# A change to a kernel

A Trainium2 kernel in Tile. Each change is traced through the code before it is run; then its result is given, and at the end why.

## The inputs

From the reference program:

~~~python
D_MODEL = 1024
BATCH = 1
SEQ = 1024
DEPTH = 2
GRID_W = 64
CTX_LEN = 256
MIX_WIDTH = D_MODEL
F_GROUPS = 4
F_CH = MIX_WIDTH // 2 // F_GROUPS
F_WIDTH = F_GROUPS * F_CH
H_DIFF = 4
DH = MIX_WIDTH // 2 // H_DIFF // 2
DV = 2 * DH
QK_WIDTH = H_DIFF * 2 * DH
ATT_WIDTH = H_DIFF * DV
F0 = 0
Q0 = F0 + F_WIDTH
K0 = Q0 + QK_WIDTH
V0 = K0 + QK_WIDTH
G0 = V0 + ATT_WIDTH
EVEN_IN = G0 + MIX_WIDTH
CONV_WIDTH = MIX_WIDTH
CONV_K = 3
ODD_IN = 4 * CONV_WIDTH
N_EVEN = (DEPTH + 1) // 2
N_ODD = DEPTH // 2
ROPE_BASE = 10000.0
Q_BLOCK = 128
EPS = 1e-6
ATTN_SCALE = DH ** -0.5
kernel_name = "hybrid_fourier_diffattn_shortconv_dit"
_drawn_inputs = setup_inputs
def setup_inputs(seed: int = 0) -> dict:
    key = jax.random.key(seed)
    ks = jax.random.split(key, 20)
    f32 = jnp.float32
    D = D_MODEL
    nrm = lambda k, shape, s: (jax.random.normal(k, shape, f32) * s)
    return {
        "x": nrm(ks[0], (BATCH, SEQ, D), 1.0),
        "c": nrm(ks[1], (BATCH, D), 1.0),
        "ctx": nrm(ks[2], (BATCH, CTX_LEN, D), 1.0),
        "c_ctx": nrm(ks[3], (D,), 1.0),
        "norm_g": 1.0 + nrm(ks[4], (DEPTH, D), 0.02),
        "ada_w": nrm(ks[5], (DEPTH, D, 3 * D), D ** -0.5),
        "ada_b": nrm(ks[6], (DEPTH, 3 * D), 0.01),
        "even_w_in": nrm(ks[7], (N_EVEN, D, EVEN_IN), D ** -0.5),
        "even_q_norm": 1.0 + nrm(ks[8], (N_EVEN, DH), 0.02),
        "even_k_norm": 1.0 + nrm(ks[9], (N_EVEN, DH), 0.02),
        "even_lambda_q1": nrm(ks[10], (N_EVEN, DH), 0.1),
        "even_lambda_k1": nrm(ks[11], (N_EVEN, DH), 0.1),
        "even_lambda_q2": nrm(ks[12], (N_EVEN, DH), 0.1),
        "even_lambda_k2": nrm(ks[13], (N_EVEN, DH), 0.1),
        "even_subln": 1.0 + nrm(ks[14], (N_EVEN, DV), 0.02),
        "even_w_out": nrm(ks[15], (N_EVEN, MIX_WIDTH, D), MIX_WIDTH ** -0.5),
        "odd_w_in": nrm(ks[16], (N_ODD, D, ODD_IN), D ** -0.5),
        "odd_conv_w": nrm(ks[17], (N_ODD, CONV_K, CONV_WIDTH), CONV_K ** -0.5),
        "odd_w_out": nrm(ks[18], (N_ODD, CONV_WIDTH, D), CONV_WIDTH ** -0.5),
    }
def setup_inputs(seed=0):
    import zlib
    import numpy as np
    out = dict(_drawn_inputs(seed))
    spreads = {}
    factors = {'even_q_norm': 8.0,
     'even_k_norm': 8.0,
     'even_lambda_q1': 8.0,
     'even_lambda_q2': 3.592,
     'even_subln': 7.583}
    for name, (base, spread) in spreads.items():
        noise = np.random.default_rng([zlib.crc32(name.encode()), seed]).standard_normal(out[name].shape)
        drawn = base * np.exp(spread * noise) if base else spread * noise
        out[name] = __import__('jax').numpy.asarray(drawn.astype(out[name].dtype))
    for name, factor in factors.items():
        out[name] = (out[name] * factor).astype(out[name].dtype)
    return out
~~~

## The kernel

This version passes the check below. Parts that the changes do not touch are left out, as marked.

~~~python
from contextlib import ExitStack
import numpy as np
import concourse.bass as bass
import concourse.tile as tile
from concourse import mybir
F32 = mybir.dt.float32
F32R = mybir.dt.float32r
AF = mybir.ActivationFunctionType
ALU = mybir.AluOpType
AX = mybir.AxisListType
PSUM = bass.MemoryType.PSUM
ENG = mybir.EngineType
MANUAL = {ENG.PE, ENG.DVE, ENG.Activation, ENG.Pool}
P = 128
D = 1024
DV = 128
T = 1024
TC = 256
KT = 8
NTC = TC // P
NK = NTC + T // P
NKEY = NK * P
NH = 4
EPS = 1e-6
LAM0 = 0.2
NB = 512
POOLK = 256
S_C, S_G, S_B, S_CW, S_SUB, S_QG, S_KG, S_L = 0, 16, 32, 80, 104, 105, 169, 233
S_N = 489
def block_kernel(tc, A):
    nc = tc.nc
    es = ExitStack()
    pools = {}
    def opn(name, side="left", space=None):
        kw = dict(name=name, bufs=1, side=side, reuse_waits="tile")
        if space is not None:
            kw["space"] = space
        cm = tc.tile_pool(**kw)
        pools[name] = (cm, cm.__enter__())
        return pools[name][1]
    def cls(*names):
        for n in names:
            pools.pop(n)[0].__exit__(None, None, None)
    f32 = lambda t: t.bitcast(F32)
    hsl = [slice(0, NB), slice(NB, T)]
    halves = lambda t: [t[:, h] for h in hsl]
    def part(src, o, eng):
        nc.scalar.copy(out=o[:, 0, :], in_=src)
        eng.tensor_tensor(out=o[:, 1, :], in0=src, in1=f32(o[:, 0, :]), op=ALU.subtract)
        return o
    const = opn("const")
    hp = opn("h")
    wp = opn("w")
    pst = opn("pst", space=PSUM)
    acc = opn("acc", space=PSUM)
    adap = opn("ada", "right")
    hcp = opn("hc", "right")
    small = const.tile([P, S_N], F32, name="small")
    nc.sync.dma_start(out=small, in_=A["small"])
    cst = const.tile([P, 2 + P], F32, name="cst")
    nc.sync.dma_start(out=cst, in_=A["cst"])
    sel, ident = cst[:, 0:2], cst[:, 2:2 + P]
    ones = const.tile([P, P], F32, name="ones")
# ... lines 64 to 71 stand in the diff
            t = hp.tile([P, NB], F32, name="xt", tag="h", bufs=33)
            nc.sync.dma_start(out=t, in_=A["xT"][k, :, half * NB:(half + 1) * NB])
            xs[half][k] = t
    cs = const.tile([P, KT, 32], F32, name="cs")
    nc.vector.memset(cs, 0.0)
    nc.scalar.activation(
        out=cs[:, :, 0:2], in_=small[:, S_C:S_C + 16].rearrange("p (k r) -> p k r", r=2), func=AF.Silu)
    shiftc = [const.tile([P, KT, 2], F32, name=f"shift{L}") for L in range(2)]
    sc = [const.tile([P, KT, 2], F32, name=f"sc{L}") for L in range(2)]
    gate = [const.tile([P, KT], F32, name=f"gate{L}") for L in range(2)]
    bias1 = const.tile([P, 2, KT], F32, name="bias1")
    nc.vector.tensor_scalar(
        out=bias1, in0=small[:, S_B:S_B + 48].rearrange("p (l k) -> p l k", l=2)[:, :, 8:16],
        scalar1=1.0, scalar2=None, op0=ALU.add)
    def ada_load(L, j):
        ts = []
        for q in range(2):
            t = adap.tile([P, 4, NB], F32, name="ada_raw", bufs=3)
            nc.sync.dma_start(out=t, in_=A["ada"][L, j, q])
            ts.append(t)
        return ts
    def ada_half(ps, ts, kk):
        for i in range(4):
            nc.tensor.matmul(ps[32 * i:32 * i + 32, :], lhsT=cs[:, i + 4 * kk, :], rhs=ts[kk][:, i, :],
                             start=kk == 0, stop=kk == 1)
    def ada_first(ps, t):
        for i in range(KT):
            nc.tensor.matmul(ps[32 * (i % 4):32 * (i % 4) + 32, :2 * P], lhsT=cs[:, i, :], rhs=t[:, i, :], start=i < 4,
                             stop=i > 3)
    def ada_ev(ps, n=NB):
        ev = post.tile([P, NB], F32, name="ada_ev", tag="o", bufs=4)
        nc.scalar.copy(out=ev[:, :n], in_=ps[:, :n])
        return ev
    def ada_col(L, j, ev, ks=None):
        nb = 2 if ks else 4
        ps2 = pst.tile([P, 8], F32, name="ps_col", tag="t", bufs=2)
        for b in range(nb):
            nc.tensor.matmul(ps2[:, 2 * b:2 * b + 2], lhsT=ev[:, b * P:(b + 1) * P], rhs=sel, start=True, stop=True)
        ada_use(L, j, ps2[:, :2 * nb].rearrange("p (b r) -> p b r", r=2), ks)
    def ada_use(L, j, p3, ks=None):
        n = p3.shape[2]
        bb = S_B + 24 * L
        if j < 4:
            ks = ks or slice(2 * j, 2 * j + 2)
            nk = ks.stop - ks.start
            nc.vector.tensor_tensor(
                out=shiftc[L][:, ks, :n], in0=p3[:, 0:nk, :],
                in1=small[:, bb + ks.start:bb + ks.stop].unsqueeze(2).broadcast_to([P, nk, n]), op=ALU.add)
            nc.vector.tensor_tensor(
                out=sc[L][:, ks, :n], in0=p3[:, nk:2 * nk, :],
                in1=bias1[:, L, ks].unsqueeze(2).broadcast_to([P, nk, n]), op=ALU.add)
            nc.vector.tensor_tensor(
                out=sc[L][:, ks, :n], in0=sc[L][:, ks, :n],
                in1=small[:, S_G + 8 * L + ks.start:S_G + 8 * L + ks.stop].unsqueeze(2).broadcast_to([P, nk, n]),
                op=ALU.mult)
        else:
            ks = slice(4 * (j - 4), 4 * (j - 4) + 4)
            nc.vector.tensor_tensor(
                out=gate[L][:, ks], in0=p3[:, :, 0],
                in1=small[:, bb + 16 + 4 * (j - 4):bb + 16 + 4 * (j - 4) + 4], op=ALU.add)
    wpools = [[wp, 6]]
    wq, W, wsrc = [], [], []
    def wraw():
        if wsrc:
            raw = wp.tile([P, P * KT], F32, name="wraw", bufs=2)
            nc.sync.dma_start(out=raw, in_=wsrc.pop(0))
            wq.append(raw)
    def whalf(raw, w, c, eng):
        nc.scalar.copy(out=w[0][:, c], in_=raw[:, c])
        eng.tensor_tensor(out=w[1][:, c], in0=raw[:, c], in1=f32(w[0][:, c]), op=ALU.subtract)
    def wtiles():
        pool, nhi = wpools[0]
        wpools.append(wpools.pop(0))
        W.append(tuple(pool.tile([P, P * KT], F32R, name=q, bufs=nhi) for q in ("whi", "wlo")))
        return W[-1]
    def wnext(n=1, eng=nc.vector):
        for _ in range(n):
            if not wq:
                return
            whalf(wq.pop(0), wtiles(), slice(0, P * KT), eng)
            wraw()
    def squares_sum(tiles, n, pool):
        a = [pool.tile([P, NB], F32, name="ssq", tag="th", bufs=2) for _ in range(2)]
        def step(k):
            dst = a[k % 2]
            if k < 2:
                nc.scalar.activation(out=dst[:, :n], in_=tiles[k], func=AF.Square)
            else:
                sq = pool.tile([P, NB], F32, name="sq", tag="o", bufs=4)
                nc.scalar.activation(out=sq[:, :n], in_=tiles[k], func=AF.Square)
                nc.vector.tensor_add(out=dst[:, :n], in0=dst[:, :n], in1=sq[:, :n])
            if k == KT - 1:
                nc.vector.tensor_add(out=a[0][:, :n], in0=a[0][:, :n], in1=a[1][:, :n])
        return step, a[0]
    def token_sums(parts, n):
        ps = pst.tile([P, 8], F32, name="ps_ss", tag="t", bufs=2)
        for i in range(n // P):
            for a in parts:
                nc.tensor.matmul(ps[:, i:i + 1], lhsT=a[:, i * P:(i + 1) * P], rhs=ones[:, 0:1],
                                 start=a is parts[0], stop=a is parts[-1])
        return ps
    def rms_diag(ps, n, pool, tag):
        nt = n // P
        rs = const.tile([P, 4], F32, name="rs", bufs=2)
        nc.vector.tensor_scalar(out=rs[:, :nt], in0=ps[:, :nt], scalar1=1.0 / D, scalar2=EPS,
                                op0=ALU.mult, op1=ALU.add)
        nc.gpsimd.tensor_tensor(out=rs[:, :nt], in0=rs[:, :nt], in1=mhalf[:, :nt], op=ALU.pow)
        dg = pool.tile([P, NB], F32, name="dg", tag=tag[0], bufs=tag[1])
        nc.vector.tensor_tensor(out=dg[:, :n].rearrange("p (t q) -> p t q", t=nt),
                                in0=ident.unsqueeze(1).broadcast_to([P, nt, P]),
                                in1=rs[:, :nt].unsqueeze(2).broadcast_to([P, nt, P]), op=ALU.mult)
        return dg
    def ps_rows(dg, n):
        psr = pst.tile([P, NB], F32, name="ps_r", tag="t", bufs=2)
        nc.tensor.matmul(psr[:, :n], lhsT=ones, rhs=dg[:, :n], start=True, stop=True)
        return psr
    def rms_rows(dg, n, pool, tag):
        psr = ps_rows(dg, n)
        r = pool.tile([P, NB], F32, name="r", tag=tag[0], bufs=tag[1])
        nc.scalar.copy(out=r[:, :n], in_=psr[:, :n])
        return r
    def modulated(xs, n, L, ks, col, pool, tag, bufs, eng):
        hs = []
        for k in ks:
            x = xs[k]
            nc.vector.tensor_scalar(out=x, in0=x, scalar1=sc[L][:, k, col:col + 1],
                                    scalar2=shiftc[L][:, k, col:col + 1], op0=ALU.mult, op1=ALU.add)
            hi = pool.tile([P, n], F32R, name="hhi", tag=tag, bufs=bufs)
            nc.scalar.copy(out=hi, in_=x)
            hs.append((hi, pool.tile([P, n], F32R, name="hlo", tag=tag, bufs=bufs)))
        for k, (hi, lo) in zip(ks, hs):
            eng.tensor_tensor(out=lo, in0=xs[k], in1=f32(hi), op=ALU.subtract)
        return hs
    post = opn("post", "right")
    l2 = const.tile([P, 2], F32, name="l2")
    neglam = const.tile([P, 1], F32, name="neglam")
    g08 = const.tile([P, 1], F32, name="g08")
    def lam():
        lw = post.tile([P, 2, 64], F32, name="lw", tag="sqk", bufs=1)
        l4 = small[:, S_L:S_L + 256].rearrange("p (v d) -> p v d", v=4)
        nc.vector.tensor_mul(out=lw, in0=l4[:, 0:4:2, :], in1=l4[:, 1:4:2, :])
        nc.vector.tensor_reduce(out=l2, in_=lw, op=ALU.add, axis=AX.X)
# ... lines 214 to 220 stand in the diff
                            op0=ALU.mult)
    nc.vector.tensor_copy(out=gains[:, 1, :], in_=small[:, S_KG:S_KG + 64])
    kd = tc.dram_tile((2, NH, P, NK, P), F32, name="kd")
    qd = tc.dram_tile((2, NH, P, KT, P), F32, name="qd")
    vd = tc.dram_tile((NH, P, NK, P), F32, name="vd")
    def proj_step(ps, tt, c, k):
        if tt < NTC:
            hh, hl = (a[:, tt * P:(tt + 1) * P] for a in HC[k])
        else:
            half, o = divmod(tt - NTC, 4)
            hh, hl = (a[:, o * P:(o + 1) * P] for a in H[half][k])
        whi, wlo = (w[:, (k % 2) * NB:(k % 2 + 1) * NB] for w in W[4 * c + k // 2])
        nc.tensor.matmul(ps, lhsT=hh, rhs=whi, start=k == 0, stop=False)
        nc.tensor.matmul(ps, lhsT=hl, rhs=whi, start=False, stop=False)
        nc.tensor.matmul(ps, lhsT=hh, rhs=wlo, start=False, stop=k == KT - 1)
    jobs, cols = [], []
    def tick(q=None):
        q = jobs if q is None else q
        if q:
            q.pop(0)()
    def proj_tok(tt, c, at=()):
        ps = acc.tile([P, NB], F32, name="ps_tok", tag="acc", bufs=6)
        for k in range(KT):
            if k in at:
                tick()
            if k == 7:
                tick(cols)
            proj_step(ps, tt, c, k)
        return ps
    def qk_norm(ps):
        sq = post.tile([P, NB], F32, name="sqk", bufs=1)
        nc.scalar.activation(out=sq, in_=ps, func=AF.Square)
        s8 = post.tile([P, 8], F32, name="s8", bufs=2)
        nc.vector.tensor_reduce(out=s8, in_=sq.rearrange("p (a d) -> p a d", d=64), op=ALU.add, axis=AX.X)
        nc.gpsimd.tensor_scalar(out=s8, in0=s8, scalar1=1.0 / 64, scalar2=EPS, op0=ALU.mult, op1=ALU.add)
        nc.gpsimd.tensor_tensor(out=s8, in0=s8, in1=mhalf, op=ALU.pow)
        return s8
    def qk_scaled(ps, s8):
        kn = post.tile([P, NB], F32, name="kn", bufs=2)
        nc.vector.tensor_tensor(out=kn.rearrange("p (a d) -> p a d", d=64), in0=ps.rearrange("p (a d) -> p a d", d=64),
                                in1=s8.unsqueeze(2).broadcast_to([P, 8, 64]), op=ALU.mult)
        return kn
    def qk_a(ps, w, tt, kn=None):
        kn = kn or qk_scaled(ps, qk_norm(ps))
        k3 = kn.rearrange("p (a d) -> p a d", d=64)
        ctx_ = w == 1 and tt < NTC
        if not ctx_:
            t = tt - NTC
            t1, t2 = gt[w]
            o = post.tile([P, NB], F32, name="ko", tag="o", bufs=4)
            o5 = o.rearrange("p (a c s j) -> p a c s j", a=8, c=2, s=2)
            k5 = kn.rearrange("p (a c s j) -> p a c s j", a=8, c=2, s=2)
            g2 = t2[:, t, :].rearrange("p (c s j) -> p c s j", c=2, s=2)
            for s in range(2):
                nc.vector.tensor_tensor(out=o5[:, :, :, s, :], in0=k5[:, :, :, 1 - s, :],
                                        in1=g2[:, :, s, :].unsqueeze(1).broadcast_to([P, 8, 2, 16]), op=ALU.mult)
            nc.vector.tensor_tensor(out=k3, in0=k3, in1=t1[:, t:t + 1, :].broadcast_to([P, 8, 64]), op=ALU.mult)
        od = post.tile([P, NB], F32, name="od", bufs=4)
        if ctx_:
            nc.vector.tensor_tensor(out=od.rearrange("p (a d) -> p a d", d=64), in0=k3, op=ALU.mult,
                                    in1=gains[:, 1:2, :].broadcast_to([P, 8, 64]))
# ... lines 282 to 286 left out
    def qk_t(od, w, tt):
        pt = pst.tile([P, NB], F32, name="ps_t", tag="t", bufs=2)
        for a in range(NH):
            nc.tensor.transpose(pt[:, a * P:(a + 1) * P], od[:, a * P:(a + 1) * P], ident)
        th = post.tile([P, NB], F32R, name="th", tag="th", bufs=2)
        nc.scalar.copy(out=th, in_=pt)
        tl = post.tile([P, NB], F32R, name="tl", tag="tl", bufs=2)
        nc.vector.tensor_sub(out=tl, in0=pt, in1=f32(th))
# ... lines 295 to 301 left out
    H = [[None] * KT for _ in range(2)]
# ... lines 303 to 316 left out
    accs = [acc.tile([P, NB], F32, name="ps_tok", tag="acc", bufs=6) for _ in first]
# ... lines 318 to 320 left out
    def m_scale(x, r, col, *ks):
        for k in ks:
            V.scalar_tensor_tensor(out=x[k], in0=x[k], scalar=sc[0][:, k, col:col + 1], in1=r, op0=ALU.mult,
                                   op1=ALU.mult)
# ... lines 325 to 328 left out
    def m_lo(x, h, col, *ks):
        for k in ks:
            V.scalar_tensor_tensor(out=h[k][1], in0=x[k], scalar=shiftc[0][:, k, col:col + 1], in1=f32(h[k][0]),
                                   op0=ALU.add, op1=ALU.subtract)
# ... lines 333 to 348 left out
    def steps(j, *tiles):
        for i in tiles:
# ... lines 351 to 354 left out
    def ada_ps():
        return pst.tile([P, NB], F32, name="ps_ada", tag="t", bufs=2)
    def rope_gains(w):
        t1 = post.tile([P, KT, 64], F32, name=f"gt1_{w}")
        G.tensor_tensor(out=t1, in0=rope[:, 0], in1=gains[:, w:w + 1, :].broadcast_to([P, KT, 64]), op=ALU.mult)
# ... lines 360 to 363 left out
        for s in range(2):
            for c in range(2):
                G.tensor_tensor(out=o4[:, :, c, s, :], in0=i4[:, :, c, s, :],
                                in1=g4[:, c, 1 - s, :].unsqueeze(1).broadcast_to([P, KT, 16]), op=ALU.mult)
        gt[w] = (t1, t2)
    HA, HB = slice(0, NB), slice(NB, 2 * NB)
# ... lines 370 to 372 left out
    for k in range(5):
        nc.tensor.matmul(accs[-1], lhsT=ones, rhs=xs[0][k], start=True, stop=True)
    ps = token_sums([a0], NB)
# ... lines 376 to 379 left out
    raw, w = wq.pop(0), wtiles()
    whalf(raw, w, HA, G)
    rows = [rms_rows(d0, NB, post, ("tl", 2)), None, None]
    ada_col(0, 0, ev, slice(0, 1))
# ... lines 384 to 391 left out
    ada_col(0, 0, ev, slice(1, 2))
# ... lines 393 to 400 left out
    def ada_next():
        psa = ada_ps()
        a = araw.pop(0)
# ... lines 404 to 406 left out
    def w_split():
        raw, w = wq.pop(0), wtiles()
# ... lines 409 to 469 left out
    qa = [qk_a(accs[0], 1, first[0], kn.pop(0))]
# ... lines 471 to 480 left out
    def ada_m(half, np_=0):
        if half == 0 and adas:
            tag, n = (("o", 4), ("gt1_1", 1), ("gt2_1", 1))[len(adas) % 3 - 2]
            evs.append((*adas.pop(0), post.tile([P, NB], F32, name="ada_sum", tag=tag, bufs=n), alds.pop()))
# ... lines 485 to 489 left out
        for i in range(4):
            k = i + 4 * half
            if i >= 4 - np_:
                nc.scalar.activation(out=ts[half][:, i, :], in_=ts[half][:, i, :], func=AF.Copy, scale=cs[:, k, 0:1])
                G.tensor_tensor(out=s, in0=s, in1=ts[half][:, i, :], op=ALU.add)
            elif k:
                V.scalar_tensor_tensor(out=s, in0=ts[half][:, i, :], scalar=cs[:, k, 0:1], in1=s, op0=ALU.mult,
                                       op1=ALU.add)
            else:
                V.tensor_scalar(out=s, in0=ts[0][:, 0, :], scalar1=cs[:, 0, 0:1], scalar2=None, op0=ALU.mult)
        if half:
            sums.append(evs.pop()[:3])
    def ada_c(L, j, s):
        ps2 = pst.tile([P, 4], F32, name="ps_col", tag="t", bufs=2)
        for b in range(4):
            nc.tensor.matmul(ps2[:, b:b + 1], lhsT=s[:, b * P:(b + 1) * P], rhs=ones[:, 0:1], start=True, stop=True)
        ada_use(L, j, ps2.unsqueeze(2))
    def ada_step(n):
        if n % 2 and sums and (len(sums) > 1 or not adas):
            cols.append(lambda a=sums.pop(0): ada_c(*a))
    for i, tt in enumerate(first):
        qk_b(*(qa.pop(0) if qa else qk_a(accs[i], 1, tt, kn.pop(0) if kn else None)))
    for tt in range(len(first), NK):
        qk_b(*qk_a(proj_tok(tt, 0, (6,) if tt > len(first) + 1 else ()), 1, tt))
    wnext(2)
    for tt in range(NK):
# ... lines 516 to 520 left out
        ps = proj_tok(tt, 1, (4,))
# ... lines 522 to 524 left out
        nc.scalar.copy(out=v, in_=ps)
# ... lines 526 to 529 left out
    for tt in range(NTC, NK):
        if tt == NTC + 1:
            wnext(2)
        if len(fins) > 2:
            qk_b(*fins.pop(0))
# ... lines 535 to 538 left out
    def wpart(g, p, ab, done, s1, out, eng=None, held=None):
# ... lines 540 to 542 left out
        if p == 5:
            src = s1()
            tt(src, b[:, lo], b[:, hi], ALU.add)
# ... lines 546 to 551 left out
        w = out(src, eng or (nc.gpsimd if p in (4, 7) else nc.vector))
# ... lines 553 to 556 left out
        done.add((g, p))
        return w
    def quarters(ps, w, x, start, mid=None):
# ... lines 560 to 567 left out
    for m in (0, 4, 2):
        qk_b(*fins.pop(0))
# ... lines 570 to 596 left out
    def g_diff(t, k, a, b):
# ... lines 598 to 600 left out
        tt(t, x[1], ALU.add)
        tt(t, y[1], ALU.subtract)
    for n in range(2):
        eo = []
        for m in (n, n + 2):
            psa = pf.pop(0) if pf else proj_tok(NTC + m, 3)
            a = v0[:, NB:T]
            nc.scalar.copy(out=a, in_=psa)
            psb = pf.pop(0) if pf else proj_tok(NTC + m + 4, 3)
            for i, op in enumerate((ALU.add, ALU.subtract)):
# ... lines 611 to 618 left out
        add = lambda o, a, b, op=ALU.add: nc.vector.tensor_tensor(out=o, in0=a, in1=b, op=op)
        row = lambda o, a: nc.vector.tensor_copy(out=o[0:1, :], in_=a[0:1, :])
        add(us[0], ea, eb)
        add(ea, ea, eb, ALU.subtract)
        add(us[2], oa, ob, ALU.subtract)
# ... lines 624 to 626 left out
        add(oa, oa, ob)
        if n == 0:
            row(oa, ob)
        for (h, l), u in zip(EO, us):
            nc.scalar.copy(out=h[:, n, :], in_=u)
# ... lines 632 to 638 left out
    def split(pool, src, n, name, bufs=1):
        hi = pool.tile([P, n], F32R, name=name + "h", bufs=bufs)
        nc.scalar.copy(out=hi, in_=src)
# ... lines 642 to 644 left out
    def fft_a(g):
        cs_ = slice(g * P, (g + 1) * P)
        pc = acc.tile([P, NB], F32, name="ps_gc", tag="acc", bufs=6)
        ps = acc.tile([P, NB], F32, name="ps_gs", tag="acc", bufs=6)
        p5 = pst.tile([P, 8], F32, name="ps_g5", tag="t", bufs=2)
# ... lines 650 to 668 left out
    def fft_b(g, ch, cl, sh, sl, dh, dl):
        p6 = pst.tile([P, 8], F32, name="ps_f5", tag="t", bufs=2)
        mid = fev.tile([P, 2], F32, name="mid", bufs=2)
        pe, po = (pst.tile([P, NB], F32, name=n, tag="t", bufs=2) if g == 3 else
                  acc.tile([P, NB], F32, name=n, tag="acc", bufs=6) for n in ("ps_fe", "ps_fo"))
        for pp, a, b, i, n in ((p6, dh, dl, 0, 2), (pe, ch, cl, 0, NB), (po, sh, sl, 2, NB)):
# ... lines 675 to 677 left out
            if n == 2:
                nc.scalar.copy(out=mid, in_=p6[:, 0:2])
        e = v0[:, 0:NB]
        nc.scalar.copy(out=e, in_=pe)
        fo = ge.tile([P, T], F32, name="fo", bufs=2)
        for h, op in enumerate((ALU.subtract, ALU.add)):
# ... lines 684 to 691 left out
    def gated(f):
        if f in fos:
            for h in [h for h in range(2) if (f, h) in sgs]:
                o = fos[f][:, hsl[h]]
                nc.gpsimd.tensor_tensor(out=o, in0=o, in1=sgs.pop((f, h)), op=ALU.mult)
# ... lines 697 to 705 left out
    def gate_half(f, half):
        ps = acc.tile([P, NB], F32, name="ps_feat", tag="acc", bufs=6)
        whi, wlo = W[16 + f]
# ... lines 709 to 713 left out
        gate_out(f, half, ge.tile([P, NB], F32, name="sg", bufs=3), ps)
# ... lines 715 to 722 left out
    def gop(g, p, eng=None):
        gops[g, p] = wpart(g, p, graws[g], gdone, lambda: ge.tile([P, NB], F32, name="s1", bufs=1),
                           lambda src, e: part(src, wp.tile([P, 2, NB], F32R, name="gop", tag="whi", bufs=6), e), eng)
    def gate_product(g, p):
        bank = "ZXZYXYXX"[p]
        if p in (1, 5, 2):
            gbanks[g, bank] = acc.tile([P, NB], F32, name="ps" + bank, tag="acc", bufs=6)
        quarters(gbanks[g, bank], gops.pop((g, p)), GB[p], p in (1, 5, 2))
        X, Y_, Z = (gbanks.get((g, i)) for i in "XYZ")
        f = 2 + 2 * g
        new = lambda: go.tile([P, NB], F32, name="go", bufs=5) if go else ge.tile([P, NB], F32, name="sg", bufs=3)
        if p in (1, 6):
            t = gouts[g, p] = new()
            nc.scalar.copy(out=t, in_=X)
        elif p in (2, 3):
            t = gouts.pop((g, {2: 1, 3: 6}[p]))
            nc.vector.tensor_tensor(out=t, in0=t, in1=(Z, Y_)[p - 2], op=ALU.add)
            gate_out(f, p - 2, t, t)
        elif p == 7:
            t = new()
            nc.scalar.copy(out=t, in_=X)
            nc.vector.tensor_tensor(out=t, in0=t, in1=Y_, op=ALU.add)
            gate_out(f + 1, 1, t, t)
        elif p == 4:
            gate_out(f + 1, 0, new(), X)
    def g_less(k, half):
        x = H[half][k + 4]
        nc.vector.tensor_tensor(out=tk[k], in0=f32(x[0]), in1=tk[k], op=ALU.subtract)
        nc.vector.tensor_tensor(out=tk[k], in0=tk[k], in1=f32(x[1]), op=ALU.add)
# ... lines 752 to 755 left out
        held = None
# ... lines 757 to 762 left out
    def rounded(src, hi):
        nc.scalar.copy(out=hi, in_=src)
# ... lines 765 to 773 left out
    def tpart(q, ks, half=None):
# ... lines 775 to 778 left out
        lagged([(lambda k=k: a(k), lambda _, k=k: rest(tk[k], q[k][:, 0, :], q[k][:, 1, :])) for k in ks])
# ... lines 780 to 803 left out
    qs = [quarter_of(t) for t in arena]
    tpart(qs[0], range(4))
# ... lines 806 to 809 left out
    qs.append(quarter_of(t4))
    for p, q in zip((5, 6, 4), qs):
        GB[p] = [(t[:, 0, :], t[:, 1, :]) for t in q]
    tpart(qs[1], range(4), 1)
# ... lines 814 to 816 left out
    for n, (g, p) in enumerate(order):
        gate_product(g, p)
        if n in (2, 3):
            tpart(qs[2], (2 * n - 4, 2 * n - 3), 0)
        if ahead:
            q = ahead.pop(0)
# ... lines 823 to 833 left out
    assert not wq and not wsrc and len(W) == 18, (len(wq), len(wsrc), len(W))
    del W[:]
    wsrc += [A["wo0"][f] for _ in range(2) for f in range(KT)]
    def w0half(i, eng=nc.gpsimd):
        if i == 0:
            W.append([])
        src = wq[0][:, i * NB:(i + 1) * NB]
        W[-1].append(part(src, wp.tile([P, 2, NB], F32R, name="wop", bufs=4), eng))
        if i == 1:
            wq.pop(0)
            wraw()
    def w0next(eng=nc.gpsimd):
        if wq:
            w0half(0, eng)
            w0half(1, eng)
# ... lines 849 to 854 left out
    av = opn("av", "right")
    Yh, Yl = [[None] * KT for _ in range(2)], [[None] * KT for _ in range(2)]
    CH = ((0, 512), (512, 512), (1024, 256))
    S = [sco.tile([P, 3 * NB], F32, name=f"S{m}") for m in range(2)]
    NG = 2 * NH
    NQ = 4 * NG
    preps, tiles, z0s, groups = {}, {}, {}, {}
    heads = [(v0, arena), (at1.tile([P, NKEY], F32, name="v1"),
                           [at1.tile([P, 2 * NKEY + T], F32R, name=f"kq{m}") for m in range(2)])]
    def att_prep(h, q):
        v, ksq = heads[h % 2]
        ks, qs, loads = [], [], []
        for m in range(2):
            rows = slice(64 * m, 64 * m + 64)
            kk, qq = [ksq[m][:, i * NKEY:(i + 1) * NKEY] for i in range(2)], ksq[m][:, 2 * NKEY:2 * NKEY + T]
            for i in range(2):
                loads.append(lambda t=qq[64 * i:64 * i + 64, :], src=qd[i, h, rows]: q.dma_start(
                    out=f32(t), in_=src.rearrange("p t d -> p (t d)")))
            for i in range(2):
                for j in range(2):
                    loads.append(lambda t=kk[i][64 * j:64 * j + 64, :], src=kd[i, h, rows]: q.dma_start(
                        out=f32(t), in_=src.rearrange("p t d -> p (t d)")))
            ks.append(kk)
            qs.append(qq)
        loads.append(lambda: q.dma_start(out=v, in_=vd[h].rearrange("p t d -> p (t d)")))
        preps[h] = (ks, qs, v)
        return loads
    def score(i, m):
        ks, qs, _ = preps[i // 8]
        q = qs[m][:, (i % 8) * P:(i % 8 + 1) * P]
        for c0, cn in CH:
            kc = slice(c0, c0 + cn)
            nc.tensor.matmul(S[m][:, kc], lhsT=q, rhs=ks[m][0][:, kc], start=True, stop=False)
            nc.tensor.matmul(S[m][:, kc], lhsT=q, rhs=ks[m][1][:, kc], start=False, stop=True)
    def rowmax(i, m):
        nm = av.tile([P, 1], F32, name=f"nm{m}", bufs=2)
        nc.vector.tensor_reduce(out=nm, in_=S[m][:, :NKEY], op=ALU.max, axis=AX.X, negate=True)
        tiles[i, m, "nm"] = nm
    def expo(i, m):
        p = (pp, av)[m].tile([P, NKEY], F32, name=f"p{m}", bufs=(4, 2)[m])
        if m == 0:
            if i % 4 == 0:
                z0s[i // 4] = av.tile([P, 4], F32, name="z0", bufs=3)
            z = z0s[i // 4][:, i % 4:i % 4 + 1]
        else:
            z = av.tile([P, 1], F32, name="z1", bufs=2)
        nc.scalar.activation(out=p, in_=S[m][:, :NKEY], func=AF.Exp, bias=tiles.pop((i, m, "nm")), accum_out=z)
        tiles[i, m] = (p, z)
    def combine(i):
        p0, z0 = tiles[i, 0]
        p1, z1 = tiles.pop((i, 1))
        c = av.tile([P, 1], F32, name="cc", bufs=2)
        nc.vector.reciprocal(out=c, in_=z1)
        nc.vector.scalar_tensor_tensor(out=c, in0=c, scalar=neglam, in1=z0, op0=ALU.mult, op1=ALU.mult)
        ks = slice(NKEY - POOLK, NKEY)
        if POOLK:
            nc.gpsimd.tensor_tensor(out=p1[:, ks], in0=p1[:, ks], in1=c.broadcast_to([P, POOLK]), op=ALU.mult)
            nc.gpsimd.tensor_tensor(out=p0[:, ks], in0=p0[:, ks], in1=p1[:, ks], op=ALU.add)
# ... lines 913 to 965 stand in the diff
        nc.gpsimd.tensor_tensor(out=yl, in0=y, in1=f32(yh), op=ALU.subtract)
        Yh[half][f], Yl[half][f] = yh, yl
    def y0(half):
        for k in range(KT):
            Y[half][k] = (Yh[half][k], Yl[half][k])
    def proj_feat2(w, half, at={}):
        ps = acc.tile([P, NB], F32, name="ps_feat", tag="acc", bufs=6)
        for k in range(KT):
            if k in at:
                at[k]()
            a, b = (w[k // 4][:, i, (k % 4) * P:(k % 4 + 1) * P] for i in range(2))
            nc.tensor.matmul(ps, lhsT=a, rhs=Y[half][k][0], start=k == 0, stop=False)
            nc.tensor.matmul(ps, lhsT=a, rhs=Y[half][k][1], start=False, stop=False)
            nc.tensor.matmul(ps, lhsT=b, rhs=Y[half][k][0], start=False, stop=k == KT - 1)
        return ps
    def fo_load(half, new, ypool, ytag):
        src, ys = {}, {}
        for g2 in (0, 2):
            st = new(g2)
            yt = [ypool.tile([P, T], F32R, name="yfo", tag=ytag, bufs=4) for _ in range(2)]
            for j in range(2):
                src[g2 + j] = st[:, j * NB:(j + 1) * NB]
                ys[g2 + j] = [t[:, j * NB:(j + 1) * NB] for t in yt]
                nc.sync.dma_start(out=src[g2 + j], in_=fod[g2 + j, :, half * NB:(half + 1) * NB])
        return half, src, ys
    def fo_split(half, src, ys, g, eng):
        yh, yl = ys[g]
        if eng is nc.gpsimd:
            eng.tensor_copy(out=yh, in_=src[g])
        else:
            nc.scalar.copy(out=yh, in_=src[g])
        eng.tensor_tensor(out=yl, in0=src[g], in1=f32(yh), op=ALU.subtract)
        Yh[half][g], Yl[half][g] = yh, yl
    for ld in att_prep(0, nc.sync):
        ld()
    W0AT = (5, 9, 13, 17)
    for i in range(NQ):
        if i % 8 == 0 and i // 8 + 1 < NH:
            loads = att_prep(i // 8 + 1, nc.sync)
# ... lines 1005 to 1052 stand in the diff
    man.__enter__()
    x1d = tc.dram_tile((KT, P, T), F32, name="x1d")
    def out0(half, f, ps):
        hs = hsl[half]
        xr = mp.tile([P, NB], F32, name="xr", bufs=2)
        nc.sync.dma_start(out=xr, in_=A["xT"][f, :, hs])
        if half == 0:
            x1.append(halves(xp.tile([P, T], F32, name="x1", tag="x1", bufs=KT)))
        t = x1[f][half]
        nc.vector.scalar_tensor_tensor(out=t, in0=ps, scalar=gate[0][:, f:f + 1], in1=xr, op0=ALU.mult,
                                       op1=ALU.add)
        nc.sync.dma_start(out=x1d[f, :, hs], in_=t)
        if f == 0:
            nc.scalar.activation(out=ssq[half][0], in_=t, func=AF.Square)
        else:
            s = vv[:, 0:NB]
            nc.scalar.activation(out=s, in_=t, func=AF.Square)
            if f < KT - 1:
                nc.vector.tensor_add(out=ssq[half][0], in0=ssq[half][0], in1=s)
            else:
                ssq[half].append(s)
    def stats1(half):
        return rms_diag(token_sums(ssq[half], NB), NB, mp, ("xr", 2))
    def mod1(half, ks, r):
        for k in ks:
            t = x1[k][half]
            nc.vector.tensor_mul(out=t, in0=t, in1=r)
            nc.scalar.activation(out=t, in_=t, func=AF.Identity, scale=sc[1][:, k, 0:1], bias=shiftc[1][:, k, 0:1])
    pend.append(proj_feat2(W[2], 0))
    cls("at1", "av")
    mp = opn("m")
    xp = opn("x1")
    x1 = []
    ssq = [[mp.tile([P, NB], F32, name="x1ss", bufs=2)] for half in range(2)]
    vv = mp.tile([P, T], F32, name="vv")
    fo = fo_load(1, lambda g2: f32(arena[0][:, g2 // 2 * T:g2 // 2 * T + T]), pp, "p0")
    for g in range(4):
        fo_split(*fo, g, nc.gpsimd)
    BSRC = {1: 0, 2: 2, 3: 3, 4: 2, 5: 0, 6: 0, 7: 1}
    lows = []
    def low():
        for o, src, k in lows:
            nc.vector.tensor_tensor(out=o[:, 1, :], in0=src, in1=f32(o[:, 0, :]), op=ALU.subtract)
        lows.clear()
    def bop(p, x, k):
        q = [*x[k], *x[k + 4 if p not in (1, 5) else k]]
        i = {5: (0, 1, 0), 7: (1, 1, 3), 6: (0, 3, 0), 4: (2, 2, 0)}.get(p)
        if lows and lows[0][2] == k:
            low()
        if i:
            nc.vector.tensor_tensor(out=q[i[0]], in0=q[i[1]], in1=q[i[2]], op=ALU.subtract)
        low()
        o = arena[p - 1][:, k * T:(k + 1) * T].rearrange("p (i t) -> p i t", i=2) if p < 3 else \
            hB.tile([P, 2, NB], F32R, name=f"B{p}", bufs=4)
        nc.scalar.copy(out=o[:, 0, :], in_=q[BSRC[p]])
# ... lines 1108 to 1119 left out
                    t = hB.tile([P, KT * P], F32, name="wraw", tag="B3", bufs=4)
                else:
                    t = (w2, wp)[(g + (g > 2)) % 2].tile([P, KT * P], F32, name="wraw", bufs=2)
# ... lines 1123 to 1127 left out
    def wop(g, p, eng=None, later=False, held=None):
        pool = wpools[0]
        wpools.append(wpools.pop(0))
        rest = []
        def out(src, e):
# ... lines 1133 to 1135 left out
            nc.scalar.copy(out=o[:, 0, :], in_=src)
            rest.append(lambda: e.tensor_tensor(out=o[:, 1, :], in0=src, in1=f32(o[:, 0, :]), op=ALU.subtract))
            return o
        wops[g, p] = wpart(g, p, raws[g], done, lambda: w2.tile([P, NB], F32, name="s1", bufs=1), out, eng, held)
# ... lines 1140 to 1146 left out
    def product(g, p, mid=None, later=False):
        bank = "ZXZYXYXX"[p]
        start = p in (1, 5, 2)
        if start:
            banks[g, bank] = pst.tile([P, NB], F32, name="ps" + bank, tag="t", bufs=2) \
                if (g, p) in ((2, 5), (16, 5), (17, 2)) else acc.tile([P, NB], F32, name="psY", bufs=2) if (g, p) == (1, 2) \
                else acc.tile([P, NB], F32, name="ps" + bank, bufs={"X": 3, "Y": 2, "Z": 1}[bank])
        quarters(banks[g, bank], wops.pop((g, p)), [(x[:, 0, :], x[:, 1, :]) for x in B[p]], start, mid)
# ... lines 1155 to 1160 left out
    def finish1(g, p):
        ct, gated = divmod(g, 2)
# ... lines 1163 to 1165 left out
        if p == 1:
            if g == 1:
                us[g] = [mp.tile([P, NB], F32, name="y", tag="x1ss", bufs=2) for _ in range(2)]
            elif gated:
# ... lines 1170 to 1178 left out
        if p == 1:
            nc.scalar.copy(out=h0, in_=X)
        elif p == 2:
            nc.vector.tensor_tensor(out=h0, in0=h0, in1=Z, op=ALU.add)
            if gated:
                nc.scalar.activation(out=h0, in_=h0, func=AF.Silu)
        elif p == 6:
            nc.scalar.copy(out=h1, in_=X)
        elif p == 7:
            c = part22[g] = mp.tile([P, NB], F32, name="c22", tag="xr", bufs=2)
            nc.scalar.copy(out=c, in_=X)
            nc.vector.tensor_tensor(out=c, in0=c, in1=Y_, op=ALU.add)
        elif p == 4:
            nc.vector.tensor_tensor(out=h0, in0=h0, in1=X, op=ALU.mult)
            if gated and g > 1:
                nc.vector.tensor_mul(out=h0, in0=h0, in1=vv[:, 0:NB])
        elif p == 3:
            nc.vector.tensor_tensor(out=h1, in0=h1, in1=Y_, op=ALU.add)
            if gated:
                nc.scalar.activation(out=h1, in_=h1, func=AF.Silu)
            nc.vector.tensor_tensor(out=h1, in0=h1, in1=part22.pop(g), op=ALU.mult)
# ... lines 1200 to 1210 left out
    def conv(ct, u):
        cw = [small[:, S_CW + 3 * ct + i:S_CW + 3 * ct + i + 1] for i in range(3)]
        for h in hsl:
            nc.scalar.activation(out=vv[:, h], in_=u[:, h], func=AF.Copy, scale=cw[1])
        def tap(i, d, q):
            nc.vector.scalar_tensor_tensor(out=vv[:, d], in0=u[:, q], scalar=cw[i], in1=vv[:, d], op0=ALU.mult,
                                           op1=ALU.add)
        for i, d, q, n in ((0, 1, 0, 256), (2, 0, 1, 256), (0, 257, 258, 254), (2, 258, 257, 254),
                           (0, 513, 514, 255), (2, 514, 513, 255), (0, 770, 769, 254), (2, 769, 770, 254)):
            tap(i, slice(d, d + n), slice(q, q + n))
        for i, d, q in ((0, (511, 768), (256, 1023)), (0, (512, 769), (257, 512)), (2, (256, 512), (511, 769)),
                        (2, (257, 1023), (512, 768))):
            tap(i, *(slice(a, b + 1, b - a) for a, b in (d, q)))
# ... lines 1224 to 1230 left out
    def finish2(g, p):
        f = 2 * (g - 16)
        X, Y_, Z = (banks.get((g, i)) for i in "XYZ")
        def take(ps, i, q):
# ... lines 1235 to 1238 left out
            nc.vector.scalar_tensor_tensor(out=xr, in0=ps, scalar=gate[1][:, q[0]:q[0] + 1], in1=xr, op0=ALU.mult,
                                           op1=ALU.add)
# ... lines 1241 to 1244 left out
        elif p == 2:
            take(Z, 1, (f, 0))
        elif p == 6:
            take(X, 0, (f, 1))
        elif p == 7:
            take(X, 0, (f + 1, 1))
            take(Y_, 1, (f + 1, 1))
        elif p == 4:
            take(X, 1, (f + 1, 0))
        elif p == 3:
# ... lines 1255 to 1267 left out
    for half in range(2):
        y0(half)
        for f in range(KT):
# ... lines 1271 to 1279 left out
            if pend:
                ps = pend.pop(0)
            else:
                ps = proj_feat2(W[half * KT + f], half)
# ... lines 1284 to 1290 left out
            if half == 1 and f == 0:
                dg = stats1(0)
            if half == 1 and f == 1:
                r = vv[:, NB:T]
                nc.scalar.copy(out=r, in_=ps_rows(dg, NB))
# ... lines 1296 to 1308 left out
    held = []
    def stats_mid():
        late["dg"] = stats1(1)
    def rows_mid():
        late["r"] = ps_rows(late["dg"], NB)
# ... lines 1314 to 1316 left out
    def scaled(k):
        t = x1[k][1]
        V.scalar_tensor_tensor(out=t, in0=t, scalar=scm(k), in1=late["r"], op0=ALU.mult, op1=ALU.mult)
    def less(k, out, a, b):
        V.scalar_tensor_tensor(out=out, in0=a, scalar=shm(k), in1=b, op0=ALU.add, op1=ALU.subtract)
    def hi(p, k):
        o = B[p][k] = hB.tile([P, 2, NB], F32R, name=f"B{p}", bufs=4) if p != 3 or k < 2 else \
            xp.tile([P, 2, NB], F32R, name="B3", tag="x1", bufs=KT)
        nc.scalar.copy(out=o[:, 0, :], in_=x1[k + 4 * (BSRC[p] // 2)][BSRC[p] % 2])
    def lo(p, k, eng):
        o = B[p][k]
        eng.tensor_tensor(out=o[:, 1, :], in0=x1[k + 4 * (BSRC[p] // 2)][BSRC[p] % 2], in1=f32(o[:, 0, :]),
# ... lines 1329 to 1345 left out
    nc.scalar.activation(out=l2[:, 0:1], in_=ones[:, 0:1], func=AF.Silu)
    product(0, 1)
    wop(1, 5, V, held=held)
# ... lines 1349 to 1449 left out
    cls("hB", "w2", "x1", "m", "w", "wacc", "pst", "at0", "const")
# ... lines 1451 to 1460 left out
def _constants():
# ... lines 1462 to 1475 left out
    for i, fn in enumerate((np.cos, np.cos, np.sin, np.sin)):
        k = _FOLD[i % 2::2]
        m = fn(2 * np.pi * ((n * k) % 1024) / 1024)
        m[0] = (k % 4 == 0, np.ones(256), np.zeros(256), np.where(k % 4 == 1, 1, -1))[i]
        t.append([q.reshape(2, P, 256).transpose(1, 0, 2) for q in _split(m)])
# ... lines 1481 to 1489 left out
def _layout(i):
# ... lines 1491 to 1495 left out
    rep = lambda v: np.broadcast_to(v.reshape(1, -1), (P, v.size))
    cc = np.stack([x["c"][0], x["c_ctx"]], 1).reshape(8, P, 2).transpose(1, 0, 2).reshape(P, 16)
    cw = x["odd_conv_w"][0].T.reshape(8, P, 3).transpose(1, 0, 2).reshape(P, 24)
    d["small"] = np.concatenate(
# ... lines 1500 to 1535 left out
~~~

## The check

Each version is built for the chip and then run in the instruction-level simulator with its race detector on. The run must end, and the outputs must be finite and agree with the reference within bounds. A version can fail by a data race, a semaphore race, a deadlock, NaN or inf, wrong values, a read of memory that it has not written, or a refusal by the build. The simulator fills memory that was never written with NaN and refuses most reads of bytes that still belong to an earlier tile. Tile gives a tile its slot at its first write; tiles of one tag take their slots in the order in which the code first writes them, while other ready work may be reordered; a deadlock over slots is found when the kernel is built.

## Change 1, to the kernel above

~~~diff
--- before.py
+++ after.py
@@ -64,8 +64,6 @@
     nc.vector.memset(ones, 1.0)
     mhalf = const.tile([P, 8], F32, name="mhalf")
     nc.vector.memset(mhalf, -0.5)
-    ones_dv = const.tile([P, 1], F32, name="ones_dv")
-    nc.vector.memset(ones_dv, 1.0 / P)
     xs = [[None] * KT for _ in range(2)]
     def load_x(half):
         for k in range(KT):
@@ -214,7 +212,7 @@
         nc.scalar.activation(out=l2, in_=l2, func=AF.Exp)
         nc.vector.tensor_sub(out=neglam, in0=l2[:, 1:2], in1=l2[:, 0:1])
         nc.vector.tensor_scalar(out=neglam, in0=neglam, scalar1=-LAM0, scalar2=None, op0=ALU.add)
-        nc.vector.tensor_scalar(out=g08, in0=small[:, S_SUB:S_SUB + 1], scalar1=1.0 - LAM0, scalar2=None,
+        nc.vector.tensor_scalar(out=g08, in0=small[:, S_SUB:S_SUB + 1], scalar1=(1.0 - LAM0) * DV ** 0.5, scalar2=None,
                                 op0=ALU.mult)
     gains = post.tile([P, 2, 64], F32, name="gains")
     nc.vector.tensor_scalar(out=gains[:, 0, :], in0=small[:, S_QG:S_QG + 64], scalar1=0.125, scalar2=None,
@@ -913,53 +911,54 @@
         ks = slice(0, NKEY - POOLK)
         nc.vector.scalar_tensor_tensor(out=p0[:, ks], in0=p1[:, ks], scalar=c, in1=p0[:, ks], op0=ALU.mult,
                                        op1=ALU.add)
-    def turn(i, c):
-        n = min(4, NK - 4 * c)
+    def turn(a, c):
         pt = pst.tile([P, NB], F32, name="ps_t", tag="t", bufs=2)
-        p0 = tiles[i, 0][0]
-        for j in range(n):
-            k = 4 * c + j
-            nc.tensor.transpose(pt[:, j * P:(j + 1) * P], p0[:, k * P:(k + 1) * P], ident)
-        at = av.tile([P, NB], F32, name="aT", bufs=4)
-        nc.scalar.copy(out=at[:, :n * P], in_=pt[:, :n * P])
-        groups[i, c] = at
-    def values(i):
-        g, j = divmod(i, 4)
-        v = preps[i // 8][2]
-        ps = pst.tile([P, NB], F32, name="ps_av", tag="t", bufs=2)[:, :P]
-        for k in range(NK):
-            nc.tensor.matmul(ps, lhsT=groups[i, k // 4][:, (k % 4) * P:(k % 4 + 1) * P],
-                             rhs=v[:, k * P:(k + 1) * P], start=k == 0, stop=k == NK - 1)
+        for n in range(4):
+            k, p0 = 2 * c + n // 2, tiles[a + n % 2, 0][0]
+            nc.tensor.transpose(pt[:, n * P:(n + 1) * P], p0[:, k * P:(k + 1) * P], ident)
+        at = av.tile([P, NB], F32, name="aT", bufs=5)
+        nc.scalar.copy(out=at, in_=pt)
+        groups[a, c] = at
+    def values(a, keys):
+        v = preps[a // 8][2]
+        if keys[0] == 0:
+            groups[a, "ps"] = pst.tile([P, NB], F32, name="ps_av", tag="t", bufs=2)[:, :2 * P]
+        for k in keys:
+            nc.tensor.matmul(groups[a, "ps"], lhsT=v[:, k * P:(k + 1) * P],
+                             rhs=groups[a, k // 2][:, (k % 2) * 2 * P:(k % 2 + 1) * 2 * P], start=k == 0,
+                             stop=k == NK - 1)
+    def outputs(a):
+        g, j = divmod(a, 4)
         if j == 0:
-            o = av.tile([P, 4, P], F32, name="o", bufs=2)
-            ss = av.tile([P, 4], F32, name="ss", bufs=2)
+            o = av.tile([P, NB], F32, name="o", bufs=2)
+            sq = av.tile([P, NB], F32, name="osq", bufs=1)
             sg = av.tile([P, NB], F32, name="sga", bufs=2)
             nc.sync.dma_start(out=sg, in_=sgd[g // 2, :, (g % 2) * NB:(g % 2 + 1) * NB])
-            groups[g, "f"] = [o, ss, sg]
-        o, ss, _ = groups[g, "f"]
-        nc.vector.tensor_copy(out=o[:, j, :], in_=ps)
-    def squares(i):
-        g, j = divmod(i, 4)
-        o, ss, _ = groups[g, "f"]
-        sq = av.tile([P, P], F32, name="osq", bufs=1)
-        nc.scalar.activation(out=sq, in_=o[:, j, :], func=AF.Square, accum_out=ss[:, j:j + 1])
+            groups[g, "f"] = [o, sq, sg]
+        o, sq, _ = groups[g, "f"]
+        ps, qs = groups.pop((a, "ps")), slice(j * P, (j + 2) * P)
+        nc.vector.tensor_scalar(out=o[:, qs], in0=ps, scalar1=g08, scalar2=None, op0=ALU.mult)
+        nc.scalar.activation(out=sq[:, qs], in_=ps, func=AF.Square)
     def fin_a(g, eng=nc.gpsimd):
-        o, ss, _ = groups[g, "f"]
+        o, _, sg = groups[g, "f"]
         z0 = z0s.pop(g)
         nc.gpsimd.tensor_tensor(out=z0, in0=z0, in1=z0, op=ALU.mult)
-        nc.gpsimd.tensor_scalar(out=z0, in0=z0, scalar1=EPS, scalar2=None, op0=ALU.mult)
-        nc.gpsimd.tensor_scalar(out=ss, in0=ss, scalar1=1.0 / DV, scalar2=None, op0=ALU.mult)
-        nc.gpsimd.tensor_tensor(out=ss, in0=ss, in1=z0, op=ALU.add)
-        nc.gpsimd.tensor_tensor(out=ss, in0=ss, in1=mhalf[:, 0:4], op=ALU.pow)
-        eng.tensor_tensor(out=o, in0=o, in1=ss.unsqueeze(2).broadcast_to([P, 4, P]), op=ALU.mult)
+        nc.gpsimd.tensor_scalar(out=z0, in0=z0, scalar1=EPS * DV, scalar2=None, op0=ALU.mult)
+        dg = av.tile([P, 4, P], F32, name="dg", bufs=1)
+        nc.gpsimd.tensor_tensor(out=dg, in0=ident.unsqueeze(1).broadcast_to([P, 4, P]),
+                                in1=z0.unsqueeze(2).broadcast_to([P, 4, P]), op=ALU.mult)
+        eng.tensor_tensor(out=o, in0=o, in1=sg, op=ALU.mult)
+        groups[g, "d"] = dg
+    def fin_m(g):
+        ps = pst.tile([P, NB], F32, name="ps_o", tag="t", bufs=2)
+        nc.tensor.matmul(ps, lhsT=ones, rhs=groups.pop((g, "d")).rearrange("p j d -> p (j d)"), start=True, stop=False)
+        nc.tensor.matmul(ps, lhsT=ones, rhs=groups[g, "f"][1], start=False, stop=True)
+        groups[g, "m"] = ps
     def fin_b(g):
         f, half = NH + g // 2, g % 2
-        o, _, sg = groups.pop((g, "f"))
-        pt = pst.tile([P, NB], F32, name="ps_o", tag="t", bufs=2)
-        for j in range(4):
-            nc.tensor.transpose(pt[:, j * P:(j + 1) * P], o[:, j, :], ident)
-        y = av.tile([P, NB], F32, name="y", bufs=1)
-        nc.vector.scalar_tensor_tensor(out=y, in0=pt, scalar=g08, in1=sg, op0=ALU.mult, op1=ALU.mult)
+        y, _, _ = groups.pop((g, "f"))
+        nc.vector.scalar_tensor_tensor(out=y, in0=groups.pop((g, "m")), scalar=mhalf[:, 0:1], in1=y, op0=ALU.pow,
+                                       op1=ALU.mult)
         yh = yao.tile([P, NB], F32R, name="yh", tag="y", bufs=16)
         nc.scalar.copy(out=yh, in_=y)
         yl = yao.tile([P, NB], F32R, name="yl", tag="y", bufs=16)
@@ -1005,48 +1004,58 @@
         if i % 8 > 1:
             for _ in range(min(3, len(loads))):
                 loads.pop(0)()
+        odd, a = i % 2, i - 3 - (i + 1) % 2
         score(i, 0)
-        if i >= 2:
-            turn(i - 2, 0)
-            turn(i - 2, 1)
+        if a >= 0 and odd:
+            turn(a, 0)
+            turn(a, 1)
+        elif a >= 0:
+            turn(a, 4)
+            values(a, range(0, 4))
+        if a >= 2 and odd:
+            outputs(a - 2)
         rowmax(i, 0)
         if i:
             combine(i - 1)
-        if i >= 3:
-            squares(i - 3)
-        if i >= 6 and i % 4 == 2:
-            fin_a((i - 6) // 4)
+        if a >= 4 and a % 4 == 0 and odd:
+            fin_a((a - 4) // 4)
         expo(i, 0)
         score(i, 1)
-        if i >= 2:
-            turn(i - 2, 2)
+        if a >= 0 and odd:
+            turn(a, 2)
+            if a >= 6 and a % 4 == 2:
+                fin_m((a - 6) // 4)
+            turn(a, 3)
+        elif a >= 0:
+            values(a, range(4, NK))
         rowmax(i, 1)
+        if a >= 6 and a % 4 == 2 and odd:
+            fin_b((a - 6) // 4)
         expo(i, 1)
-        if i >= 2:
-            values(i - 2)
-        if i >= 7 and i % 4 == 3:
-            fin_b((i - 7) // 4)
         if i == 4:
             fo = fo_load(0, lambda g2: av.tile([P, T], F32, name="src", bufs=2), pp, "yfo")
         if i in W0AT:
             w0half(W0AT.index(i) % 2)
         if i in (8, 12, 16, 20):
             fo_split(*fo, i // 4 - 2, nc.gpsimd)
-    turn(NQ - 2, 0)
-    turn(NQ - 2, 1)
+    turn(NQ - 4, 4)
+    fin_m(NG - 2)
+    values(NQ - 4, range(NK))
+    fin_b(NG - 2)
     combine(NQ - 1)
-    squares(NQ - 3)
     cls("sco")
     acc = opn("acc", space=PSUM)
     Y = [[None] * KT for _ in range(2)]
     y0(0)
-    pend = [proj_feat2(W[0], 0, {1: lambda: turn(NQ - 2, 2), 2: lambda: values(NQ - 2), 4: lambda: turn(NQ - 1, 0),
-                                 5: lambda: (turn(NQ - 1, 1), squares(NQ - 2)), 7: lambda: turn(NQ - 1, 2)})]
-    values(NQ - 1)
-    squares(NQ - 1)
+    pend = [proj_feat2(W[0], 0, {1: lambda: outputs(NQ - 4), 2: lambda: turn(NQ - 2, 0), 3: lambda: turn(NQ - 2, 1),
+                                 4: lambda: turn(NQ - 2, 2), 5: lambda: turn(NQ - 2, 3),
+                                 6: lambda: turn(NQ - 2, 4)})]
+    values(NQ - 2, range(NK))
+    outputs(NQ - 2)
     fin_a(NG - 1, nc.vector)
     pend.append(proj_feat2(W[1], 0))
     w0next(eng=nc.vector)
+    fin_m(NG - 1)
     fin_b(NG - 1)
     man.__exit__(None, None, None)
     man = tc.manual_schedule(engines={ENG.PE})
~~~

### Trace

1. Hunks in order.
   - `ones_dv` is removed.
   - `g08` gains a factor `DV ** 0.5`.
   - `turn` transposes two query tiles for two key tiles into one `pst` tag "t" tile and copies it to `aT`, now bufs=5.
   - `values` takes a pair and a key range, and accumulates a `[P, 256]` feature-major `ps_av`.
   - `squares` becomes `outputs`, writing `o` (bufs=2) and `osq` (now `[P, NB]`, bufs=1).
   - `fin_a` builds `dg` (bufs=1); the new `fin_m` sums by matmul into `ps_o`; `fin_b` uses `pow` on Vector.
   - The attention loop and its tail are reordered around `a = i - 3 - (i + 1) % 2`.

2. Is the arithmetic kept? The value before scaling is O = sum of (p0 + c·p1)·v, and the normalised output is O / sqrt(ss/DV + EPS·z0²). That equals O·sqrt(DV) / sqrt(ss + EPS·DV·z0²). `g08` carries `DV ** 0.5` and z0 becomes z0²·`EPS * DV`, so the factors agree. `dg[p, j, q] = ident[p, q]·z0[p, j]`; `lhsT=ones` sums over p and gives z0[q, j] at column j·128+q on every partition. `osq` summed over its 128 partitions gives ss per token. The values agree.

3. Do columns match? `turn(a, c)` puts n=0 at key 2c of tile a, n=1 at key 2c of a+1, and n=2,3 at key 2c+1. `values` takes columns `(k % 2) * 2 * P` onward, 256 wide, so key k gets tiles a, a+1 in order. With NK=10, c runs 0..4. `outputs` writes columns j·128 to (j+2)·128 with j in {0, 2}. `g08` is `[P, 1]` by feature, which is now the partition, and `sg` is feature-major too. Shapes close.

4. Operands. `fin_b`'s `scalar_tensor_tensor` has one PSUM tensor, one SBUF tensor and an SBUF pointer scalar; the Trainium skill's PSUM page allows Vector one PSUM tensor input. `pow` on Vector: the Trainium skill does not say; the printed code uses it on Pool only. The Pool instructions in `fin_a` touch only SBUF. `ones_dv` has no printed reader.

5. Loop trips. i=3: a=0, turns 0 to 3; p0 of tile 1 was combined at i=2. i=4: a=0, turn 4 and all values. i=5: a=2, `outputs(0)`. i=7: a=4, `outputs(2)` then `fin_a(0)`. i=9: a=6, `outputs(4)`, later `fin_m(0)`, then `fin_b(0)`. i=31: a=28, `outputs(26)`, `fin_a(6)`. The tail does `fin_m(6)`, `fin_b(6)`, `outputs(28)`, `turn(30, ..)`, `outputs(30)`, `fin_a(7)`, `fin_m(7)`, `fin_b(7)`. Every group is covered.

6. Slots of `p0` (bufs=4): at i=4, tiles 0 to 3 are live; `turn(0, 4)` comes before `expo(4, 0)` and is the last reader of tile 0. That closes. `aT` bufs=5: the five of pair a are read by `values` at i=a+4, and the next is written at i=a+5. That closes. `z0` bufs=3: group g is consumed at i=4g+7 and group g+3 is first written at 4g+12. `dg` bufs=1: `fin_a(1)` at i=11 follows `fin_m(0)` at i=9. All close.

7. PSUM tag "t", two slots: at i=5 `ps_av` of pair 0 holds one while `turn(2, 0)` and `turn(2, 1)` pass through the other; each is released by its own copy. Slots come from a free pool, so `turn(2, 1)` can take the slot `turn(2, 0)` left, and `outputs(0)` then frees `ps_av`.

8. `osq` has bufs=1. Is its tile done before the next is first written? For group 0 it is written by `outputs(0)` (i=5) and `outputs(2)` (i=7). Its reader is `fin_m`: `rhs=groups[g, "f"][1]`. `fin_m(0)` runs at a=6, that is i=9, by `if a >= 6 and a % 4 == 2: fin_m((a - 6) // 4)`. But earlier in that same trip stands `if a >= 2 and odd: outputs(a - 2)`, which is `outputs(4)`: g=1, j=0. It takes a new `osq` tile and writes it with the Square on ScalarE. The only slot still belongs to group 0.

9. Follow the cycle at i=9. ScalarE order as written: copy of `turn(6, 0)`, copy of `turn(6, 1)`, the Square of `outputs(4)`, `expo(9, 0)`, copy of `turn(6, 2)`. The Square needs the `osq` slot, so it waits for the matmul in `fin_m(0)`. TensorE order: `score(9, 0)`, turns 0 and 1, `score(9, 1)`, `turn(6, 2)`, then `fin_m(0)`. `fin_m(0)` needs a "t" slot: one is `ps_av` of pair 4, held until the waiting Square reads it, and the other is `turn(6, 2)`, held until its copy, which stands behind the Square on ScalarE. So Square waits for `fin_m(0)`, and `fin_m(0)` waits for Square or for a copy behind it.

10. Does this hold only if ScalarE keeps the written order? The line that opens the `man` around the attention loop is not printed. If ScalarE were free, the copy of `turn(6, 2)` could pass the Square, `fin_m(0)` would get a slot, and the cycle would dissolve. The printed evidence points the other way: `MANUAL` names PE, DVE, Activation and Pool, and after the attention `man.__exit__` is followed directly by a new `manual_schedule(engines={ENG.PE})`, a switch with no purpose unless the earlier set was wider. With Activation in the set, the queue is in written order and nothing opens the cycle.

11. The tail, for comparison: `fin_m(NG - 2)` is called before `outputs(NQ - 4)`, so group 7's `osq` there waits on something already issued. Only the loop has the inverted order, first at i=9 and again at each later group.

12. Weighing: arithmetic, indices and the other slot counts hold. The one fault is `osq` with one slot, whose next tile is written before its previous reader is issued in the same trip. Given the in-order ScalarE queue, it is met on every schedule, and slot deadlocks are found at build. The remaining doubt is the unprinted engine set. The forecast is a deadlock over slots.

Verdict before the run: it deadlocks (chance of passing: 13 in 100).

### Result

The version deadlocked.

~~~text
DeadlockException: Deadlock detected!
Tile wraw_3673 (needed by I-3674, InstDMACopy from kernel.py::135) is waiting for a slot of tag 'wraw' (without tag= or offset=, a tile's tag is its name) of pool 'w' (bufs=2); all of that tag's slots are held by wraw_3145, wraw_3147.
Tile sga_4092 (needed by I-4093, InstDMACopy from kernel.py::936) is waiting for a slot of tag 'sga' (without tag= or offset=, a tile's tag is its name) of pool 'av' (bufs=2); all of that tag's slots are held by sga_3623, sga_3864.
Tile osq_3622 (needed by I-3626, InstActivation from kernel.py::941) is waiting for a slot of tag 'osq' (without tag= or offset=, a tile's tag is its name) of pool 'av' (bufs=1); all of that tag's slots are held by osq_3402.
Tile ps_o_3650 (needed by I-3651, InstMatmult from kernel.py::954) is waiting for a slot of tag 't' of pool 'pst' (bufs=2); all of that tag's slots are held by ps_av_3566, ps_t_3643.
If the tiles on a line above must be live at the same time, raise bufs= for their tag or give some of them another tag.
  line 1538, in kernel: with tile.TileContext(nc, schedule_with_timeline_sim=True) as tc:
~~~

## Trying a fix

Steps 8 and 9 found it: `osq_3622` is the Square's tile in `outputs(4)`, `osq_3402` group 0's; `ps_o_3650` is `fin_m(0)`, blocked by `ps_av_3566` and `ps_t_3643`. The reader must be issued before the overwrite; moving `fin_m` ahead needs no space, unlike a second `osq` slot.

~~~diff
--- before.py
+++ after.py
@@ -1013,4 +1013,6 @@
             turn(a, 4)
             values(a, range(0, 4))
+        if a >= 6 and a % 4 == 2 and odd:
+            fin_m((a - 6) // 4)
         if a >= 2 and odd:
             outputs(a - 2)
@@ -1024,6 +1026,4 @@
         if a >= 0 and odd:
             turn(a, 2)
-            if a >= 6 and a % 4 == 2:
-                fin_m((a - 6) // 4)
             turn(a, 3)
         elif a >= 0:
~~~

`fin_m(0)` now waits only for the copy of `turn(6, 1)`, which precedes the Square on ScalarE. It releases `osq`, and `outputs(4)` then frees `ps_av`. The new risk is that `ps_o` holds one of two "t" slots until `fin_b`; turns 2 and 3 can pass through the other. `dg` exists since i=7, and the tail already has this order. Vector `pow` remains a hidden risk, but a pass is likely. Chance of passing: 83 in 100.

The patched version was refused by the build.

~~~text
DOES NOT COMPILE: (TensorScalarPtr: I-3662)Source Kernel "kernel:"File "kernel.py",line 960 [INTERNAL_ERROR] [NCC_IXCG864] ISA check failed
 6# 0x00005626650DF59B in bin/walrus_driver
[cut]
~~~

### A second try, on top of the first

The first fault is gone: no slot deadlock shows, and another fault that it hid now does. Counting from the Square at line 941, line 960 is the `scalar_tensor_tensor` in `fin_b`, the `TensorScalarPtr` whose ISA check failed; the text is cut and names no field. The old `fin_b` used the same instruction with a PSUM input, a `[P, 1]` pointer and two `mult`, so `op0=ALU.pow`, which the change brought in, is the likely offender. Every other printed `pow` is a Pool `tensor_tensor`. A repair has to supply the power there, but Pool cannot read PSUM, so `ps_o` must first reach SBUF. The group's `dg` tile is free after the first matmul of `fin_m`; reusing `osq` would hold the single slot again before the Square.

~~~diff
--- before.py
+++ after.py
@@ -952,12 +952,14 @@
     def fin_m(g):
         ps = pst.tile([P, NB], F32, name="ps_o", tag="t", bufs=2)
-        nc.tensor.matmul(ps, lhsT=ones, rhs=groups.pop((g, "d")).rearrange("p j d -> p (j d)"), start=True, stop=False)
+        d = groups.pop((g, "d")).rearrange("p j d -> p (j d)")
+        nc.tensor.matmul(ps, lhsT=ones, rhs=d, start=True, stop=False)
         nc.tensor.matmul(ps, lhsT=ones, rhs=groups[g, "f"][1], start=False, stop=True)
-        groups[g, "m"] = ps
+        nc.scalar.copy(out=d, in_=ps)
+        nc.gpsimd.tensor_tensor(out=d, in0=d, in1=mhalf[:, 0:1].broadcast_to([P, NB]), op=ALU.pow)
+        groups[g, "m"] = d
     def fin_b(g):
         f, half = NH + g // 2, g % 2
         y, _, _ = groups.pop((g, "f"))
-        nc.vector.scalar_tensor_tensor(out=y, in0=groups.pop((g, "m")), scalar=mhalf[:, 0:1], in1=y, op0=ALU.pow,
-                                       op1=ALU.mult)
+        nc.vector.tensor_tensor(out=y, in0=y, in1=groups.pop((g, "m")), op=ALU.mult)
         yh = yao.tile([P, NB], F32R, name="yh", tag="y", bufs=16)
         nc.scalar.copy(out=yh, in_=y)
~~~

Vector now does only a `mult` of two SBUF tiles, and `pow` stands on Pool as a `tensor_tensor`, a form the passing kernel used. The copy frees `ps_o` ahead of the Square, without a cycle. `dg` is held until `fin_b(0)` at i=9, and `fin_a(1)` needs its slot at i=11. No space is added. Remaining risks are the broadcast operand with `pow` and a further refusal hidden by the cut message; a pass is likely. Chance of passing: 88 in 100.

The patched version passed the check.

The run confirms that both the slot cycle and the ISA refusal are gone; the patched version was not run on a chip. The patch cures both faults. It gives up the fused power and product on Vector, for a ScalarE copy and a Pool `pow` per group. The pass does not isolate `pow` as the refused field, since the whole instruction was replaced. Two sentences of the tries are too strict. The reader need not be issued before the overwrite, so long as nothing that it waits for is that write or stands behind it. Nor does the power have to be supplied on Pool: a ScalarE `Sqrt` with a Vector `reciprocal` is another way, which was not run.

## Why change 1 failed

A slot comes free after its tile's last access, so with `bufs=1` that access may not wait on the next tile's first write or on work queued behind it. This is Tile's rule, which the message does not spell out. In the earlier kernel `osq` was also `bufs=1`, but it was scratch: only `accum_out=ss[:, j:j + 1]` was read afterwards.

The second fault has its own rule: the build checks every instruction's form, so an operation accepted in one instruction on one engine is not thereby legal in another instruction or on another engine. The earlier `fin_b` had two `mult`; the `pow` stood in `fin_a`, on Pool.

On a chip. The build stops while the instructions are being ordered, so no program exists and nothing reaches a chip.

The trace in hindsight. Steps 8 and 9 decided the first result. Their order of events stands, and so do the trips in steps 5, 6 and 11.

Step 10 rested on left-out lines, namely the opening of the manual schedule around the attention loop, and inferred that ScalarE keeps the written order. The deadlock agrees with that, although the opening line remains unprinted.

Step 4 raised the doubt about `pow` on Vector, but step 12 counted only the engine set as remaining doubt. The first try's build then refused the instruction of `fin_b` that holds it. The patched version, with `pow` on Pool only, passed; this bears the doubt out without testing `pow` alone. The change thus had two faults, so "The one fault" in step 12 is false; the forecast named the one that the build met first.

To carry over. When a one-slot scratch tile gains a later reader, check in each loop trip that this reader can run before the next tile's first write: neither its place in its engine's queue nor its own PSUM slot may wait on that write or on work queued behind it. When an operation moves to another engine or into another instruction, look for a line that already runs it in that form there, and keep the doubt in the weighing if there is none.
